# Hybrid decoder layer step: LRU, attention, memory branches, then gated FFN

A Trainium2 kernel in Tile, and a series of changes to it. Each change is traced through the code, then its result is given.

Most weights are streamed by `W`, most fp32 operands are split into an F32R high part and a remainder, and `mm3` forms a product from three matmuls into a PSUM bank. Large tiles share 42 SBUF slots of tag `s`, granted at first write in code order. Side work is written as generators in two lanes, which `pump` advances between matmul groups and `drain` runs to the end. After the branches, nine token tiles pass the output projection and `post_mix`, `put_ops` builds 28 operand tiles from `h2` for the up-projection, and the down-projection adds six groups into `acc` before `tail_out` stores the result. Tracked reads and writes of each tile, DRAM tiles included, become the semaphore waits between engines and DMAs.

## The inputs

The reference program's inputs, by name, type and shape:

~~~text
x_prompt: float32 [1, 1024, 1024]
x_sample: float32 [8, 8, 1024]
mem_prompt: float32 [1, 256, 1024]
cache_k: float32 [1, 20, 128, 8, 2, 64]
cache_v: float32 [1, 20, 128, 8, 128]
page_table: int32 [8, 2]
cache_mem_k: float32 [1, 8, 256, 4, 256]
cache_mem_v: float32 [1, 8, 256, 4, 256]
state_lru_h: float32 [1, 8, 1024]
state_lru_conv: float32 [1, 8, 3, 1024]
state_ffn_conv: float32 [1, 8, 2, 6144]
g_pre_mix: float32 [1, 1024]
w_in: float32 [1, 1024, 9216]
w_lru_conv: float32 [1, 4, 1024]
b_lru_conv: float32 [1, 1024]
w_rg_a: float32 [1, 8, 128, 128]
b_rg_a: float32 [1, 1024]
w_rg_i: float32 [1, 8, 128, 128]
b_rg_i: float32 [1, 1024]
lru_lambda: float32 [1, 1024]
lambda_q1: float32 [1, 64]
lambda_k1: float32 [1, 64]
lambda_q2: float32 [1, 64]
lambda_k2: float32 [1, 64]
g_subln: float32 [1, 128]
g_mem: float32 [1, 1024]
w_mem_kv: float32 [1, 1024, 2048]
w_br_lru: float32 [1, 1024, 1024]
w_br_attn: float32 [1, 1024, 1024]
w_br_mem: float32 [1, 1024, 1024]
w_out: float32 [1, 1024, 1024]
g_post_mix: float32 [1, 1024]
g_pre_ffn: float32 [1, 1024]
w_up: float32 [1, 1024, 6144]
w_ffn_conv: float32 [1, 3, 6144]
b_ffn_conv: float32 [1, 6144]
w_down: float32 [1, 3072, 1024]
g_post_ffn: float32 [1, 1024]
~~~

## The kernel

This version passes the check below. Parts that the changes do not touch are left out, as marked.

~~~python
from collections import deque
from contextlib import ExitStack
import concourse.bass as bass
import concourse.tile as tile
from concourse import mybir
from concourse._compat import with_exitstack
F32 = mybir.dt.float32
F32R = mybir.dt.float32r
I32 = mybir.dt.int32
AF = mybir.ActivationFunctionType
ALU = mybir.AluOpType
AX = mybir.AxisListType.X
D = 1024
NC = 8
TP = 1024
TS = 64
T = TP + TS
NB = 8
NH = 8
NMH = 4
NFF = 24
GROUPS = ((0, 384), (384, 384), (768, 320))
EPS = 1e-6
NEG = -1e30
LAM_INIT = 0.8 - 0.6 * 1.0
SLOT = 1088
NSLOT = 42
NFG = 4
PRAW = 3
PSP = 2
PRT = 2
LX2 = 3
LX1 = 0
OS = (2, 3, 4, 4, 4)
TB = 10
RA = (1.7, 0.9)
RV = (1.7, 0.9)
RC = (1.6, 1.4)
RG = (1.0, 2.0)
RH = (1.5, 1.5)
SUM = 3
BC = 5
NY1 = 1
AVL = 6
LT = 3
YT = 8
WD = 4
XD = 5
RU = (1.5, 2.0)
NYF = 4
RP = 1.0
OPA = 2
NP1 = 2
LAG0 = 3
RB = (1.0, 1.0)
NY2 = 1
RO = 1.5
MD = 2
RD = 2.0
RF = 0.5
@with_exitstack
def layer_step(ctx: ExitStack, tc: tile.TileContext, a: dict, outs: list):
    nc = tc.nc
    pe, act, dve, pool, sp = nc.tensor, nc.scalar, nc.vector, nc.gpsimd, nc.sync
    cpool = ctx.enter_context(tc.tile_pool(name="const", bufs=1))
    spool = ctx.enter_context(tc.tile_pool(name="slots", bufs=NSLOT))
    mpool = ctx.enter_context(tc.tile_pool(name="small", bufs=1))
    ppool = ctx.enter_context(tc.tile_pool(name="psum", bufs=8, space=bass.MemoryType.PSUM))
    dpool = ctx.enter_context(tc.tile_pool(name="dram", bufs=1, space=bass.MemoryType.DRAM))
    uid = [0]
    def nm(p):
        uid[0] += 1
        return f"{p}{uid[0]}"
    def slot(shape=(128, T), dt=F32, name="s"):
        n = 1
        for d in shape[1:]:
            n *= d
        assert n <= SLOT
        return spool.tile(list(shape), dt, tag="s", name=nm(name))
    def bank(shape=(128, 512)):
        return ppool.tile(list(shape), F32, tag="b", bufs=8, name=nm("ps"))
    def tmp(n, dt=F32, bufs=TB):
        return mpool.tile([128, 384], dt, tag="t384", bufs=bufs, name=nm("t"))
    def tiny(n, bufs=24):
        return mpool.tile([128, 8], F32, tag="tiny", bufs=bufs, name=nm("y"))
    def const(shape, dt=F32, name="c"):
        return cpool.tile(list(shape), dt, name=nm(name))
    def f(x):
        return x.bitcast(F32)
# ... lines 90 to 92 left out
    def later(fn, delay=1):
        later_q.append([delay, fn])
    lanes = (deque(), deque())
    side = lanes[0]
    def tick():
        for e in list(later_q):
            e[0] -= 1
        while later_q and later_q[0][0] < 0:
            later_q.popleft()[1]()
    def advance(lane):
        for gen in list(lane):
            try:
                tail = next(gen)
            except StopIteration:
                lane.remove(gen)
                continue
            if not tail:
                break
    credit = [0.0, 0.0]
    def pump(*rates, tk=True):
        if tk:
            tick()
        for i, r in enumerate(rates):
            credit[i] += r
            while credit[i] >= 1.0:
                credit[i] -= 1.0
                advance(lanes[i])
    def drain(which=(0, 1)):
        while any(lanes[i] for i in which):
            tick()
            for i in which:
                advance(lanes[i])
    last_mm = [None]
    def load(dst, src):
        ins = sp.dma_start(dst, src)
        if last_mm[0] is not None:
            tc.add_manual_dep(ins.ins, last_mm[0].ins.name,
                              mybir.DependencyInfo(mybir.DependencyClass.NoSync, mybir.DependencyReason.SCHED_ONLY),
                              reason="queue order")
    def split(src, hi, lo, on_lo=None):
        act.copy(hi, src)
        (on_lo or dve).tensor_tensor(lo, src, f(hi), ALU.subtract)
    def mm3(ps, lh, ll, rh, rl, start, stop):
        pe.matmul(ps, lhsT=lh, rhs=rh, start=start, stop=False)
        pe.matmul(ps, lhsT=lh, rhs=rl, start=False, stop=False)
        last_mm[0] = pe.matmul(ps, lhsT=ll, rhs=rh, start=False, stop=stop)
# ... lines 139 to 150 left out
    def cols(w, c0, width=128, k0=0, kn=8):
        return (w[k0 * 128:(k0 + kn) * 128, c0:c0 + width].rearrange("(k p) m -> p k m", p=128),
                [128, kn, width])
    class Stream:
        def __init__(self):
            self.specs = []
            self.raw = {}
            self.hl = {}
            self.i = 0
        def load(self, i):
            if i < len(self.specs) and i not in self.raw and i not in self.hl:
                src, shape = self.specs[i][1]
                t = slot(shape, F32, "wr")
                load(t, src)
                self.raw[i] = t
        def split(self, i):
            if i < len(self.specs) and i not in self.hl:
                self.load(i)
                t = self.raw.pop(i)
                shape = self.specs[i][1][1]
                hi = slot(shape, F32R, "wh")
                lo = slot(shape, F32R, "wl")
                (dve.tensor_copy if i == 1 else act.copy)(hi, t)
                eng = dve if self.specs[i][0][0] in ("mkv", "o") and i % 2 else pool
                eng.tensor_tensor(lo, t, f(hi), ALU.subtract)
                self.hl[i] = (hi, lo)
        def get(self, key):
            i = self.i
            assert self.specs[i][0] == key, (self.specs[i][0], key)
            self.split(i)
            self.i += 1
            return self.hl.pop(i)
        def ahead(self, raw=2, sp_=1, end=None):
            n = raw + sp_ if end is None else max(0, min(raw + sp_, end - self.i))
            for j in range(min(sp_, n)):
                self.split(self.i + j)
            for j in range(sp_, n):
                self.load(self.i + j)
    W = Stream()
    w_in = a["w_in"][0]
# ... lines 191 to 193 left out
    OFF = dict(x=0, y=D, q=2 * D, k=3 * D, v=4 * D, c=5 * D, g=6 * D)
    def add(key, spec):
        W.specs.append((key, spec))
    for p in range(8):
        for kb in range(2):
            add(("mkv", p, kb), cols(w_mkv, p * 256, 256, kb * 4, 4))
    for c in range(NC):
        add(("y", c), cols(w_in, OFF["y"] + c * 128))
        add(("x", c), cols(w_in, OFF["x"] + c * 128))
    def add_br(b, wname, lag):
        for j in range(NC + lag):
            if j < NC:
                add(("g", b, j), cols(w_in, OFF["g"] + b * D + j * 128))
            if j >= lag:
                add(("b", b, j - lag), cols(a[wname][0], (j - lag) * 128))
    LAG = 2
    LRU_LAG = 3
    add_br(0, "w_br_lru", LAG0)
    for hp in range(4):
        for h in (2 * hp, 2 * hp + 1):
            add(("q", h), cols(w_in, OFF["q"] + h * 128))
            add(("k", h), cols(w_in, OFF["k"] + h * 128))
            if h % 2 == 0:
                for kb in range(2):
                    add(("v", hp, kb), cols(w_in, OFF["v"] + hp * 256, 256, kb * 4, 4))
    for c in range(NC):
        add(("c", c), cols(w_in, OFF["c"] + c * 128))
    add_br(1, "w_br_attn", NC)
    add_br(2, "w_br_mem", LAG)
    O_START = len(W.specs)
    for k in range(NC):
        add(("o", k), cols(a["w_out"][0], 0, D, k, 1))
    NG = NFF // NFG
# ... lines 227 to 232 left out
    PV = {}
    NPV = [0, 0]
    small = deque()
    def put_small(n):
        for _ in range(n):
            if small:
                sp.dma_start(*small.popleft())
    for i, keys in enumerate((("g_mem", "g_pre_mix"),
                              ("b_lru_conv", "w_lru_conv", "b_rg_a", "b_rg_i", "lru_lambda", "g_post_mix",
                               "g_pre_ffn", "g_post_ffn", "g_subln"))):
        for key in keys:
# ... lines 244 to 256 left out
    for i, key in enumerate(("lambda_q1", "lambda_k1", "lambda_q2", "lambda_k2")):
        small.append((lrow[:, i, :], a[key].to_broadcast([128, 64])))
    strow = slot([32, 1024], name="strow")
    small.append((strow[0:8, :], a["state_lru_h"].rearrange("o b d -> (o b) d")))
# ... lines 261 to 263 left out
    for t in range(2):
        m = slot([128, D], name="mt")
        sp.dma_start(m, a["mem_prompt"][0, t * 128:(t + 1) * 128, :])
        memtok.append(m)
        put_small(1)
    W.load(0)
    W.load(1)
    tiles = [(t, 128) for t in range(8)] + [(8, 64)]
    gtiles = (tiles[0:3], tiles[3:6], tiles[6:9])
    xin = {}
    def load_x(gi):
        for t, n in gtiles[gi]:
            x = slot([128, D], name="xt")
            src = a["x_prompt"][0, t * 128:(t + 1) * 128, :] if t < 8 else \
                a["x_sample"].rearrange("b t d -> (b t) d")
            sp.dma_start(x[:n], src)
            xin[t] = x
            put_small(2)
# ... lines 282 to 289 left out
    def tok_rstd(t, n, ss_col):
        junk = slot([128, D], name="junk")
        act.activation(out=junk[:n], in_=t[:n], func=AF.Square, accum_out=ss_col)
        v = tiny(1)
        pool.tensor_scalar(out=v[:n, 0:1], in0=ss_col, scalar1=1.0 / D, scalar2=EPS, op0=ALU.mult, op1=ALU.add)
        r = tiny(1)
        pool.tensor_tensor(r[:n, 0:1], v[:n, 0:1], mhalf[:n, 0:1], ALU.pow)
        return r
    def bcast_cols(parts):
        ps = bank()
        o = 0
        for ap, n in parts:
            pe.transpose(ps[:, o:o + n], in_=ap.to_broadcast([n, 128]), identity=ident[:n, :n])
            o += n
        return ps, o
    pv = [const([128, 16], name="pv0"), const([128, NPV[1]], name="pv1")]
    def put_params(i):
        ps = bank()
        n = NPV[i]
        pe.transpose(ps[:, 0:n], in_=rows[i][0:n, :], identity=ident[:n, :n])
        act.copy(pv[i], ps[:, 0:n])
    def P(key, c=0):
        i, o = PV[key]
        return pv[i][:, o + c:o + c + 1]
# ... lines 314 to 402 left out
    def dense(wh, wl, ah, al, g, nk=8, rate=()):
        g0, gn = GROUPS[g]
        ps = bank()
        for k in range(nk):
            if k == nk // 2:
                pump(*[r / 2 for r in rate], tk=False)
            mm3(ps[:, 0:gn], wh(k), wl(k), ah[k][:, g0:g0 + gn], al[k][:, g0:g0 + gn], k == 0, k == nk - 1)
        return ps
    def unit(key, evac, ah=hh, al=hl, gs=(0, 1, 2), rate=(1.0,), raw=2, w=None):
        wh, wl = w or W.get(key)
        for n, g in enumerate(gs):
            ps = dense(lambda k: wh[:, k, :], lambda k: wl[:, k, :], ah, al, g, rate=rate)
            evac(g, ps)
            if n == 0:
                W.ahead(raw)
            pump(*[r / 2 for r in rate])
# ... lines 419 to 429 left out
    mk_d = [dpool.tile([128, 2, 256], F32, name=f"mkd{h}") for h in range(NMH)]
    mv_d = [dpool.tile([128, 2, 256], F32, name=f"mvd{h}") for h in range(NMH)]
    def mem_tail(p, kv):
        ps = bank([128, 2, 256])
        for dc in range(2):
            for t in range(2):
                pe.transpose(ps[:, dc, t * 128:(t + 1) * 128], in_=kv[:, t, dc * 128:(dc + 1) * 128], identity=ident)
        kt = slot([128, 2, 256], name="mkt")
        act.copy(kt, ps)
        act.dma_start(mk_d[p], kt)
# ... lines 440 to 476 left out
    def finish():
        drain()
        for e in list(later_q):
            e[1]()
        later_q.clear()
# ... lines 482 to 489 left out
    XP = 3 + TP
# ... lines 491 to 494 left out
    def spad(hist):
        return mpool.tile([128, NB, 11], F32, tag="spad", bufs=6, name=nm("sp"))[:, :, 0:8 + hist]
    def evac_pad(pad, sv, hist, g, ps):
        g0, gn = GROUPS[g]
        n = min(gn, TP - g0)
        act.copy(pad[:, hist + g0:hist + g0 + n], ps[:, 0:n])
        if g == 2:
            act.copy(sv[:, :, hist:], ps[:, n:n + TS].rearrange("p (b t) -> p b t", b=NB))
    def s3(x):
        return x[:, TP:T].rearrange("p (b t) -> p b t", b=NB)
    def conv(pad, sv, hist, out, wcol, bcol, g0=0, g1=T):
        n = min(g1, TP)
        for j in range(hist + 1):
            for o, i in ((out[:, g0:n], pad[:, j + g0:j + n]), (s3(out), sv[:, :, j:j + 8]))[:2 if g1 == T else 1]:
                if j == 0:
                    dve.tensor_scalar(out=o, in0=i, scalar1=wcol(0), scalar2=bcol, op0=ALU.mult, op1=ALU.add)
                else:
                    dve.scalar_tensor_tensor(out=o, in0=i, scalar=wcol(j), in1=o, op0=ALU.mult, op1=ALU.add)
# ... lines 513 to 578 left out
        def put():
            sp.dma_start(o_lhp[0, 0:1, :], o[0:1, :])
            sp.dma_start(o_lhs[0], o[1:9, :])
            sp.dma_start(o_lcp[0, 0], o[9:12, :])
            sp.dma_start(o_lcs.rearrange("o b j d -> (o b j) d"), o[12:36, :])
# ... lines 584 to 587 left out
        def evac_y(g, ps, y=y):
            g0, gn = GROUPS[g]
            act.activation(out=y[:, g0:g0 + gn], in_=ps[:, 0:gn], func=AF.Gelu_apprx_tanh)
# ... lines 591 to 600 left out
    ms_d = [[dpool.tile([128, T], F32, name=f"msd{b}_{j}") for j in range(NC)] for b in range(2)]
    mh = [None] * NC
    ml = [None] * NC
    def branch(b, loader, rate, on_m, lag=LAG):
        sig = {}
        sig_d = [dpool.tile([128, T], F32, name=f"sgd{b}_{j}") for j in range(NC)] if lag > 4 else None
        bh = [None] * NC
        bl = [None] * NC
        for j in range(NC + lag):
            if j < NC:
                s = slot(name="sig")
                def evac_g(g, ps, s=s):
                    g0, gn = GROUPS[g]
                    act.activation(out=s[:, g0:g0 + gn], in_=ps[:, 0:gn], func=AF.Sigmoid)
                if j == 0:
                    side.append(loader(bh, bl))
                unit(("g", b, j), evac_g, rate=rate, raw=1 if j < lag or b else 2)
                if sig_d:
                    later(lambda j=j, s=s: sp.dma_start(sig_d[j], s))
                else:
                    sig[j] = s
            if j == lag - 1:
                drain()
            if j >= lag:
                jj = j - lag
                if sig_d:
                    s = slot(name="sig")
                    load(s, sig_d[jj])
                else:
                    s = sig.pop(jj)
                if b > 0:
                    mi = slot(name="mi")
                    load(mi, ms_d[b - 1][jj])
                def evac_b(g, ps, s=s):
                    g0, gn = GROUPS[g]
                    dve.tensor_tensor(s[:, g0:g0 + gn], s[:, g0:g0 + gn], ps[:, 0:gn], ALU.mult)
                    if b > 0:
                        dve.tensor_tensor(s[:, g0:g0 + gn], s[:, g0:g0 + gn], mi[:, g0:g0 + gn], ALU.add)
                unit(("b", b, jj), evac_b, ah=bh, al=bl, rate=rate, raw=1 if b else 2)
                on_m(jj, s)
    def spill_m(b):
        return lambda j, s: later(lambda: sp.dma_start(ms_d[b][j], s))
    def split_tile(src):
        hi = slot((128, T), F32R, "bh")
        lo = slot((128, T), F32R, "bl")
        split(src, hi, lo)
        return hi, lo
# ... lines 648 to 656 left out
    br_d = [[dpool.tile([128, T], F32, name=f"brd{b}_{h}") for h in range(NH)] for b in range(2)]
# ... lines 658 to 662 left out
    QK = {}
    VV = {}
    QKS = slot([128, 2, NH, TS], name="QKS")
    vs_d = [dpool.tile([TS, 256], F32, name=f"vsd{i}") for i in range(NH // 2)]
    def put_br(b, c, cs, src):
        def go():
            sp.dma_start(br_d[b][c][:, cs], src)
            done[b][c] += cs.stop - cs.start
        later(go)
    def load_br(b):
        def gen(bh, bl):
            raw = {}
            for c in range(NC + 1):
                if c < NC:
                    while done[b][c] < T:
                        yield True
                    raw[c] = slot(name="brl")
                    load(raw[c], br_d[b][c])
                    yield True
                if c:
                    bh[c - 1], bl[c - 1] = split_tile(raw.pop(c - 1))
                    yield True
        return gen
# ... lines 686 to 722 left out
    def subln_sums(sq, n):
        ps = bank()
        nt = (n + 127) // 128
        for i in range(nt):
            m = min(128, n - i * 128)
            pe.matmul(ps[0:m, i:i + 1], lhsT=sq[:, i * 128:i * 128 + m], rhs=ones[:, 0:1], start=True, stop=True)
        return ps
# ... lines 730 to 740 left out
    def attn(h):
# ... lines 742 to 746 left out
        for t in range(7 + AVL + BC):
# ... lines 748 to 791 left out
            if t < 8:
                qt = t
                L = 128 * (qt + 1)
# ... lines 795 to 871 left out
    def sattn(h):
        sq = mpool.tile([128, NB, 32], F32, tag="sq", bufs=2, name=nm("sq"))
        vs = mpool.tile([TS, 128], F32, tag="vs", bufs=2, name=nm("vs"))
# ... lines 875 to 879 left out
        K, V, KT, PR, AT, OS = {}, {}, {}, {}, {}, {}
        ost = mpool.tile([128, TS], F32, tag="ost", bufs=2, name=nm("ost"))
# ... lines 882 to 937 left out
        def out(bg):
            ps = bank()
            pe.transpose(ps[:, 0:128], in_=OS.pop(bg)[:, 0:128], identity=ident)
            dve.tensor_scalar(out=ost[:, bg * 32:(bg + 1) * 32].rearrange("p (b q) -> p b q", b=4),
                              in0=ps[:, 0:128].rearrange("p (b x) -> p b x", b=4)[:, :, 0:8],
                              scalar1=gsub, scalar2=None, op0=ALU.mult)
# ... lines 944 to 971 left out
    for hp in range(4):
        for h in (2 * hp, 2 * hp + 1):
            qq = [slot([128, TP], F32R, "qq") for _ in range(2)]
            ql = [slot([128, TP], F32R, "ql") for _ in range(2)]
            HALF = (slice(0, 64), slice(64, 128))
# ... lines 977 to 988 left out
            def k_out(h, g, kt):
# ... lines 990 to 999 left out
                def put():
                    sp.dma_start(kp_v[g0:g0 + nt * 128, h * 128:(h + 1) * 128].rearrange("(i p) m -> p i m", p=128),
                                 ko[:, 0:nt * 128].rearrange("p (i m) -> p i m", m=128))
                    if g == 2:
                        sp.dma_start(ks_v[:, h * 128:(h + 1) * 128], ko[0:TS, nt * 128:(nt + 1) * 128])
                later(put)
            def evac_k(g, ps):
# ... lines 1007 to 1022 left out
            if h % 2 == 0:
                v_chunks(hp)
            lanes[1].append(sattn(h))
    MQ = {}
    MSQ = {}
# ... lines 1028 to 1031 left out
    def load_mkv(hm):
        t = slot([128, 2, 512], name="mraw")
        load(t[:, 0, :], mk_d[hm].rearrange("p a b -> p (a b)"))
        load(t[:, 1, :], mv_d[hm].rearrange("p a b -> p (a b)"))
        mraws[hm] = t
    def mem_attn(hm):
        q = [MQ.pop(2 * hm + i) for i in range(2)]
        mkh = slot([128, 2, 2, 256], F32R, "mkvh")
        mkl = slot([128, 2, 2, 256], F32R, "mkvl")
        split(mraws.pop(hm).rearrange("p x (a b) -> p x a b", a=2), mkh, mkl, pool)
        yield False
        yield False
# ... lines 1044 to 1046 left out
        for t in range(8):
            if 4 <= t:
# ... lines 1049 to 1058 left out
                if p % 2 == 1:
                    for vc in range(2):
                        put_br(1, 2 * hm + vc, slice((p - 1) * 256, (p + 1) * 256), om[:, vc, :])
            if 2 <= t < 6:
                p = t - 2
# ... lines 1064 to 1069 left out
                tl = slot([128, 2, 256], F32R, "ptl")
                split(ps, th, tl)
                pts[p] = (th, tl)
            if t < 4:
# ... lines 1074 to 1091 left out
    def smem(hm):
        q = MSQ[hm // 2][:, hm % 2]
        K, V, KT, PR, PT, OS = {}, {}, {}, {}, {}, {}
        ost = mpool.tile([128, 2, TS], F32, tag="ost2", bufs=2, name=nm("ost"))
        def load_m(bg, src):
            ts_ = [slot([128, 2, 2, 256], name="mpg") for _ in range(2)]
            for i in range(2):
                for b in range(2):
                    load(ts_[i][:, b], src[4 * bg + 2 * i + b, :, hm, :].rearrange("(g p) d -> p g d", p=128))
            return ts_
        def trans(bg):
# ... lines 1103 to 1165 left out
        for vc in range(2):
            put_br(1, 2 * hm + vc, slice(TP, T), ost[:, vc, :])
    for c in range(NC):
        qh, ql = slot([128, TP], F32R, "cqh"), slot([128, TP], F32R, "cql")
        if c % 2 == 0:
            load_mkv(c // 2)
        def evac_c(g, ps):
            g0, gn = GROUPS[g]
            n = min(gn, TP - g0)
            split(ps[:, 0:n], qh[:, g0:g0 + n], ql[:, g0:g0 + n])
            if g == 2:
                act.copy(MSQ[c // 4][:, (c // 2) % 2, c % 2, :, 0:8], ps[:, n:n + TS].rearrange("p (b q) -> p b q", b=NB))
        unit(("c", c), evac_c, rate=RC, raw=1)
        MQ[c] = (qh, ql)
        if c % 2 == 1:
            side.append(mem_attn(c // 2))
            lanes[1].append(smem(c // 2))
    branch(1, load_br(0), RG, spill_m(1), NC)
    ms2 = dpool.tile([D, T], F32, name="ms2")
    ms2_v = ms2.rearrange("(k p) t -> p k t", p=128)
    G0, G1, G2 = (slice(g0, g0 + gn) for g0, gn in GROUPS)
    ORDER = (0, 3, 1, 4, 2, 5, 6, 7, 8)
    NTOK = [n for t, n in tiles]
    mt = {}
    def m_slots(t):
        mt[t] = (slot([128, NC, 128], F32R, "mh"), slot([128, NC, 128], F32R, "ml"))
    def m_load(t):
        n = NTOK[t]
        m_slots(t)
        load(f(mt[t][1])[:, :, 0:n], ms2_v[:, :, t * 128:t * 128 + n])
    def m_split(t):
        n = NTOK[t]
        hi, lo = mt[t]
        split(f(lo)[:, :, 0:n], hi[:, :, 0:n], lo[:, :, 0:n])
    def final_m(j, s):
        def store():
            sp.dma_start(ms2[j * 128:(j + 1) * 128, :], s)
        later(store) if j < NC - 1 else store()
        for t in ORDER[0:MD]:
            if j == 0:
                m_slots(t)
            hi, lo = mt[t]
            c = slice(t * 128, (t + 1) * 128)
            split(s[:, c], hi[:, j, :], lo[:, j, :])
        if j >= 4:
            for k in range(*((0, 1), (1, 2), (2, 3), (3, 4))[j - 4]):
                W.split(O_START + k)
        if j == 5:
            xrow(ORDER[0])
            sp.dma_start(gB, a["g_post_mix"].to_broadcast([128, D]))
    xrows = {}
    def xrow(t):
        n = NTOK[t]
        xrows[t] = slot([128, D], name="xr")
        load(xrows[t][0:n], a["x_prompt"][0, t * 128:t * 128 + n, :] if t < 8 else a["x_sample"].rearrange("b t d -> (b t) d"))
    gB = slot([128, D], name="gB")
    branch(2, load_br(1), RH, final_m)
    x2_d = dpool.tile([T, D], F32, name="x2d")
    ssq = {}
    def add_sq(key, src, gn):
        sq = tmp(gn)
        act.activation(out=sq[:, 0:gn], in_=src, func=AF.Square)
        if key not in ssq:
            ssq[key] = sq
        else:
            dve.tensor_tensor(ssq[key][:, 0:gn], ssq[key][:, 0:gn], sq[:, 0:gn], ALU.add)
    opt = {}
    h2x = [None] * NC
    h2 = []
    h2_n = [0]
    def opslot(name, p):
        if (name, p) not in opt:
            opt[name, p] = slot((128, T), F32R, "bop")
        return opt[name, p]
    def osplit(name, p, src, eng=None):
        x = opslot(name, p)
        split(src, x[:, G0], x[:, G1], eng)
    def tok_norm(ss, n):
        v = tiny(2)
        dve.tensor_tensor(v[0:n, 0:1], ss[0:n, 0:1], ss[0:n, 1:2], ALU.add)
        dve.tensor_scalar(out=v[0:n, 0:1], in0=v[0:n, 0:1], scalar1=1.0 / D, scalar2=EPS, op0=ALU.mult, op1=ALU.add)
        pool.tensor_tensor(v[0:n, 1:2], v[0:n, 0:1], mhalf[0:n, 0:1], ALU.pow)
        return v[0:n, 1:2]
    def post_mix(t, pss):
        n = NTOK[t]
        x = xrows.pop(t)
        y = slot([128, D], name="oy")
        half = [slice(512 * i, 512 * i + 512) for i in range(2)]
        ss = tiny(4)
        for i in range(2):
            act.activation(out=y[0:n, half[i]], in_=pss[i][0:n], func=AF.Square, accum_out=ss[0:n, i:i + 1])
        r = tok_norm(ss, n)
        yield False
        for i in range(2):
            dve.scalar_tensor_tensor(out=y[0:n, half[i]], in0=pss[i][0:n], scalar=r, in1=gB[0:n, half[i]],
                                     op0=ALU.mult, op1=ALU.mult)
        dve.tensor_tensor(x[0:n], x[0:n], y[0:n], ALU.add)
        ss2 = tiny(4)
        for i in range(2):
            act.activation(out=y[0:n, half[i]], in_=x[0:n, half[i]], func=AF.Square, accum_out=ss2[0:n, i:i + 1])
        r2 = tok_norm(ss2, n)
        yield False
        act.activation(out=y[0:n], in_=x[0:n], func=AF.Copy, scale=r2)
        load(x2_d[t * 128:t * 128 + n, :], x[0:n])
        yield False
        yield False
        for i in range(2):
            ps = bank([128, 4, 128])
            for q in range(4):
                pe.transpose(ps[:, q, 0:n], in_=y[0:n, i * 512 + q * 128:i * 512 + (q + 1) * 128], identity=ident[0:n, 0:n])
            for q in range(4):
                j = 4 * i + q
                o = h2[j][:, t * 128:t * 128 + n]
                if q % 2:
                    act.activation(out=o, in_=ps[:, q, 0:n], func=AF.Copy, scale=P("g_pre_ffn", j))
                else:
                    dve.tensor_scalar(out=o, in0=ps[:, q, 0:n], scalar1=P("g_pre_ffn", j), scalar2=None, op0=ALU.mult)
            yield False
        h2_n[0] += 1
    def put_ops():
        def b(kb, half, p):
            return h2[4 * kb + p][:, (G0, G1)[half]]
        while h2_n[0] < 6:
            yield True
        for kb in range(2):
            for p in range(4):
                osplit(("B11", "B21")[kb], p, b(kb, 0, p))
                yield False
        ts_ = []
        for p in range(4):
            dve.tensor_tensor(b(0, 0, p), b(0, 1, p), b(0, 0, p), ALU.subtract)
            t = tmp(384)[:, 0:384]
            dve.tensor_tensor(t, b(1, 1, p), b(0, 0, p), ALU.subtract)
            dve.tensor_tensor(b(0, 1, p), b(1, 1, p), b(0, 1, p), ALU.subtract)
            dve.tensor_tensor(b(1, 0, p), t, b(1, 0, p), ALU.subtract)
            ts_.append(t)
            yield False
        for p in range(4):
            osplit("T2", p, ts_[p])
        for name, kb, half in (("T3", 0, 1), ("T1", 0, 0), ("T4", 1, 0), ("B22", 1, 1)):
            yield False
            for p in range(4):
                osplit(name, p, b(kb, half, p))
        yield False
        while h2_n[0] < 9:
            yield True
        for j in range(NC):
            hi = opslot("B21" if j >= 4 else "B11", j % 4)[:, G2]
            lo = opslot("T2" if j >= 4 else "T1", j % 4)[:, G2]
            h2x[j] = (hi, lo)
            split(h2[j][:, G2], hi, lo)
            if j % 2:
                yield False
    def dense_x(wh, wl, xs, gn, nk, ps=None, first=True, last=True):
        ps = ps or bank()
        for k in range(nk):
            mm3(ps[:, 0:gn], wh(k), wl(k), *xs(k), first and k == 0, last and k == nk - 1)
        return ps
    sfc = a["state_ffn_conv"].rearrange("o b j d -> (o b j) d")
    fcs_v = o_fcs.rearrange("o b j d -> (o b j) d")
    acc = [None] * NC
    ffh = {}
    ffl = {}
    FS = {}
    FO = {}
    FW = NFG * 128
# ... lines 1332 to 1334 left out
    ff_d = [dpool.tile([128, T], F32, name=f"ffd{j}") for j in range(NFF)]
    def load_fs(j):
        t = tmp(256)
        sp.dma_start(t[0:16, 0:256].rearrange("p (s c) -> p s c", s=2), sfc_v[:, :, j * 128:(j + 1) * 128])
        def put():
            ps = bank()
            for s in range(2):
                pe.transpose(ps[:, s * 16:(s + 1) * 16], in_=t[0:16, s * 128:(s + 1) * 128], identity=ident[:16, :16])
            FS[j] = mpool.tile([128, 2, 16], F32, tag="fs", bufs=6, name=nm("fs"))
            act.copy(FS[j], ps[:, 0:32].rearrange("p (s r) -> p s r", s=2))
        return put
    def put_fo(j, fo):
# ... lines 1347 to 1351 left out
        def put():
            x = ft[:, 0:256].rearrange("p (s c) -> p s c", s=2)
            sp.dma_start(fcp_v[:, :, j * 128:(j + 1) * 128], x[0:2])
            sp.dma_start(fco_v[:, :, j * 128:(j + 1) * 128], x[2:18])
        later(put)
    def ffn_tail(j, pads):
        fo = mpool.tile([128, 2, 18], F32, tag="fo", bufs=6, name=nm("fo"))
# ... lines 1359 to 1372 left out
        dve.tensor_tensor(v, c, v, ALU.mult)
        later(lambda: sp.dma_start(ff_d[j], v))
        yield False
        put_fo(j, fo)
        yield False
    def pads_of(j, s):
        pad = slot([128, 2 + TP], name="up")
        sv = spad(2)
        pool.memset(pad[:, 0:2], 0.0)
        pool.tensor_copy(sv[:, :, 0:2], FS[j][:, s, :].rearrange("p (b j) -> p b j", b=NB))
        return pad, sv
    xtl, ytl, sct, ptl = {}, {}, {}, {}
    def pieces(g):
        g0, gn = GROUPS[g]
        return [(i, min(128, gn - i * 128)) for i in range((gn + 127) // 128)]
    def put_tok(g, src, half, dst, eng):
        for i, n in pieces(g):
            ps = bank([128, 4, 128])
            for q in range(4):
                pe.transpose(ps[0:n, q, :], in_=src(4 * half + q)[:, i * 128:i * 128 + n], identity=ident)
            if dst is None:
                ptl[g, i] = ps
            else:
                eng(dst[g, i][0:n, half * 512:(half + 1) * 512], ps[0:n].rearrange("p a b -> p (a b)"))
    def tail_x(g):
        g0, gn = GROUPS[g]
        for i, n in pieces(g):
            xtl[g, i] = slot([128, D], name="xtl")
            load(xtl[g, i][0:n], x2_d[g0 + i * 128:g0 + i * 128 + n, :])
    def tail_evac(g, m, o):
        gn = GROUPS[g][1]
# ... lines 1404 to 1409 left out
    def tail_out(g, src):
        g0, gn = GROUPS[g]
        if g != 2:
            for _ in range(NYF):
                yield False
        put_tok(g, lambda j: src[j], 1, None, None)
        rr = rstd_of(subln_sums(ssq.pop(("f", g)), gn), gn, D)
        for i, n in pieces(g):
            r = rr[i][0]
            y, x = ytl[g, i], xtl[g, i]
            for half in (1, 0):
                c = slice(half * 512, half * 512 + 512)
                yh = ptl[g, i][0:n].rearrange("p a b -> p (a b)") if half else y[0:n, c]
                dve.scalar_tensor_tensor(out=y[0:n, c], in0=yh, scalar=r, in1=x[0:n, c], op0=ALU.mult, op1=ALU.add)
            t0 = g0 + i * 128
            dst = o_yp[0, t0:t0 + n, :] if t0 < TP else o_ys.rearrange("b t d -> (b t) d")
            sp.dma_start(dst, y[0:n])
        yield False
    def ff_prep(fg):
        ks = range(fg * NFG, (fg + 1) * NFG)
        for k in ks:
            ffl[k] = slot((128, T), F32R, "ffl")
        cuts = [slice(g0, g0 + gn) for g0, gn in GROUPS] if fg == 0 else [slice(0, T)]
        for cut in cuts:
            for k in ks:
                load(f(ffl[k])[:, cut], ff_d[k][:, cut])
                if len(cuts) == 1:
                    yield False
# ... lines 1438 to 1440 left out
        for cut in cuts:
            for k in ks:
                split(f(ffl[k])[:, cut], ffh[k][:, cut], ffl[k][:, cut])
                yield False
    items = [(j, n) for j in range(NP1) for n in ("A11", "A12")] + \
# ... lines 1446 to 1450 left out
    def raw_w(i):
        if i >= len(items):
            return
        j, n = items[i]
        key = j, n[-1] == "g"
        if key not in raws:
            raws[key] = []
            for s in range(2):
                src, shape = cols(w_up, s * 3 * D + j * 128)
                t = slot(shape, F32, "wr")
                load(t, src)
                raws[key].append(t)
        return raws[key]
    def prep_op(i):
        if i >= len(items) or i in wops:
            return
        j, n = items[i]
        gt, vl = (t.rearrange("p k m -> p (k m)") for t in raw_w(i))
        if n == "S2":
            sums_[j] = slot([128, 2, 512], name="ws")
        s1, s2 = (sums_[j][:, x] for x in range(2)) if j in sums_ else (None, None)
        lo_, hi_ = slice(0, 512), slice(512, 1024)
        if n == "S2":
            dve.tensor_tensor(s1, vl[:, lo_], vl[:, hi_], ALU.add)
            dve.tensor_tensor(s2, s1, gt[:, lo_], ALU.subtract)
        elif n == "S3":
            dve.tensor_tensor(gt[:, lo_], gt[:, lo_], vl[:, lo_], ALU.subtract)
        elif n == "S4":
            dve.tensor_tensor(gt[:, hi_], gt[:, hi_], s2, ALU.subtract)
        src = dict(A11=gt[:, lo_], A12=gt[:, hi_], A21=vl[:, lo_], A22=vl[:, hi_], S1=s1, S2=s2,
                   S3=gt[:, lo_], S4=gt[:, hi_])[n[0:3]]
        w = slot([128, 2, 4, 128], F32R, "wop")
        split(src, w[:, 0].rearrange("p k m -> p (k m)"), w[:, 1].rearrange("p k m -> p (k m)"), pool)
        wops[i] = w
        if n in ("S4", "A22g"):
            del raws[j, n[-1] == "g"]
        if n == "S4":
            del sums_[j]
    wo = [W.get(("o", k)) for k in range(NC)]
    h2 += [slot(name="h2") for _ in range(NC)]
    xrow(ORDER[1])
    for i, t in enumerate(ORDER):
        n = NTOK[t]
        if i + 1 >= MD and i + 1 < 9 and ORDER[i + 1] not in mt:
            m_load(ORDER[i + 1])
        if i + 2 >= MD and i + 2 < 9:
            m_load(ORDER[i + 2])
        hi, lo = mt.pop(t)
        pss = [bank() for _ in range(2)]
        for k in range(NC):
            wh, wl = wo[k]
            for c in range(2):
                o, cs = pss[c][0:n], slice(512 * c, 512 * c + 512)
                pe.matmul(o, lhsT=hi[:, k, 0:n], rhs=wh[:, 0, cs], start=(k == 0), stop=False)
                pe.matmul(o, lhsT=hi[:, k, 0:n], rhs=wl[:, 0, cs], start=False, stop=False)
                last_mm[0] = pe.matmul(o, lhsT=lo[:, k, 0:n], rhs=wh[:, 0, cs], start=False, stop=(k == NC - 1))
            if k == 2 and i + 2 < 9:
                xrow(ORDER[i + 2])
            if k == 3 and i + 1 >= MD and i + 1 < 9:
                m_split(ORDER[i + 1])
            if i == 8 and k == 0:
                raw_w(0)
                fsput = {q: load_fs(q) for q in range(NP1)}
            if k % 2:
                pump(RO, RO)
        lanes[0].append(post_mix(t, pss))
        if i == 5:
            lanes[1].append(put_ops())
    del wo, hi, lo
    prep_op(0)
    prep_op(1)
    blk = {}
    def piece(w, rhs, gn, ps, first, last):
        return dense_x(lambda k: w[:, 0, k, :], lambda k: w[:, 1, k, :], rhs, gn, 4, ps, first, last)
    def op_rhs(name):
        def rhs(k):
            x = opt[name, k]
            return x[:, G0], x[:, G1]
        return rhs
    def g2_rhs(half):
        return lambda k: h2x[4 * half + k]
    for j in range(NP1):
        fsput.pop(j)()
    def gates2(s):
        s["pg"] = s.get("pg") or pads_of(s["j"], 0)
        return s["pg"]
    def vals2(s):
        s["pv"] = s.get("pv") or pads_of(s["j"], 1)
        return s["pv"]
    for i, (j, n) in enumerate(items):
        if n == "S2" and j == 0:
            while ("B22", 3) not in opt:
                pump(1.0, 1.0)
        if n == "A11g" and j == 0:
            drain()
        if n == "A11":
            blk[j] = dict(j=j)
        s = blk[j]
        with_g = j >= NP1
        prep_op(i)
        w = wops.pop(i)
        if n == "A11":
            ps = piece(w, op_rhs("B11"), 384, None, True, True)
            s["p1"] = tmp(384)[:, 0:384]
            act.copy(s["p1"], ps[:, 0:384])
        elif n == "A12":
            ps = piece(w, op_rhs("B21"), 384, None, True, True)
            dve.tensor_tensor(gates2(s)[0][:, 2:2 + 384], s["p1"], ps[:, 0:384], ALU.add)
        elif n == "S2":
# ... lines 1560 to 1581 left out
        prep_op(i + OPA)
        if n in ("A11", "A12", "A22") and with_g:
            pump(RP, RP)
        if n[-1] == "g" or with_g and n[0] == "A":
            half = int(n[2]) - 1
            if n[1] == "1":
                if half == 0:
                    s["g"] = piece(w, g2_rhs(0), 320, None, True, False)
                else:
                    piece(w, g2_rhs(1), 320, s["g"], False, True)
                    evac_pad(*gates2(s), 2, 2, s.pop("g"))
            else:
                if half == 0:
                    s["v"] = piece(w, g2_rhs(0), 320, None, True, False)
                else:
                    piece(w, g2_rhs(1), 320, s["v"], False, True)
                    evac_pad(*vals2(s), 2, 2, s.pop("v"))
        if n == "A22g" or n == "S4" and with_g:
            side.append(ffn_tail(j, (s["pg"], s["pv"])))
            del blk[j]
        if n in ("A12", "A11g"):
            raw_w(next((q for q in range(i, len(items)) if items[q][0] != j or (items[q][1][-1] == "g") != (n[-1] == "g")),
                       len(items)))
        if n == "S3" and NP1 <= j + 1 < NFF:
            fsput[j + 1] = load_fs(j + 1)
        if n == "S4" and j + 1 in fsput:
            fsput.pop(j + 1)()
        if n == "A22" and j == NFF - 1:
            lanes[1].append(ff_prep(0))
            W.ahead(1, 1)
        pump(RP, RP)
    drain((1,))
    for fg in range(NG):
        if fg + 1 < NG:
            lanes[1].append(ff_prep(fg + 1))
        fh = [ffh.pop(fg * NFG + k) for k in range(NFG)]
        fl = [ffl.pop(fg * NFG + k) for k in range(NFG)]
        last = fg == NG - 1
        if last:
            W.ahead(1, WD)
            tail_x(0)
            tail_x(1)
        if fg == 0:
            acc = [slot(name="acc") for _ in range(NC)]
        for p in range(3 if last else 1):
            for m2 in range(4):
                wh, wl = W.get(("d", fg, p, m2))
                for i in range(2):
                    m = 2 * m2 + i
                    for g in ((p,) if last else (0, 1, 2)):
                        g0, gn = GROUPS[g]
                        ps = dense(lambda k: wh[:, k, i * 128:(i + 1) * 128], lambda k: wl[:, k, i * 128:(i + 1) * 128],
                                   fh, fl, g, NFG)
                        o = acc[m][:, g0:g0 + gn]
                        if fg == 0:
                            act.copy(o, ps[:, 0:gn])
                        else:
                            dve.tensor_tensor(o, o, ps[:, 0:gn], ALU.add)
                        if last:
                            add_sq(("f", g), o, gn)
                            tail_evac(g, m, o)
                        if i == 0 and g == (p if last else 0):
                            W.ahead()
                        pump(RD, RF)
            if last:
                side.append(tail_out(p, dict(sct)))
                if p == 0:
                    tail_x(2)
        if not last:
            drain((1,))
    finish()
_OUTS = [((1, 1024, 1024), 'float32'), ((8, 8, 1024), 'float32'),
         ((1, 1, 1024, 8, 2, 64), 'float32'), ((1, 1, 1024, 8, 128), 'float32'),
         ((1, 1, 256, 4, 256), 'float32'), ((1, 1, 256, 4, 256), 'float32'),
         ((1, 1, 1024), 'float32'), ((1, 1, 3, 1024), 'float32'), ((1, 1, 2, 6144), 'float32'),
         ((1, 8, 8, 8, 2, 64), 'float32'), ((1, 8, 8, 8, 128), 'float32'),
         ((1, 8, 1024), 'float32'), ((1, 8, 3, 1024), 'float32'), ((1, 8, 2, 6144), 'float32')]
_INS = ['x_prompt', 'x_sample', 'mem_prompt', 'cache_k', 'cache_v', 'page_table', 'cache_mem_k', 'cache_mem_v',
        'state_lru_h', 'state_lru_conv', 'state_ffn_conv',
        'g_pre_mix', 'w_in', 'w_lru_conv', 'b_lru_conv', 'w_rg_a', 'b_rg_a', 'w_rg_i', 'b_rg_i', 'lru_lambda',
        'lambda_q1', 'lambda_k1', 'lambda_q2', 'lambda_k2', 'g_subln', 'g_mem', 'w_mem_kv',
        'w_br_lru', 'w_br_attn', 'w_br_mem', 'w_out', 'g_post_mix',
        'g_pre_ffn', 'w_up', 'w_ffn_conv', 'b_ffn_conv', 'w_down', 'g_post_ffn']
def kernel(**inputs):
# ... lines 1666 to 1672 left out
    for name in _INS:
        arr = _np.ascontiguousarray(inputs[name])
        arrays[f"in_{name}_dram"] = arr
        args[name] = nc.dram_tensor(f"in_{name}_dram", arr.shape, _mybir.dt.from_np(arr.dtype), kind="ExternalInput").ap()
    for i, (shape, dtype) in enumerate(_OUTS):
        dt = _mybir.dt.from_np(_np.dtype(dtype))
        outs.append(nc.dram_tensor(f"out_{i}_dram", shape, dt, kind="ExternalOutput").ap())
# ... lines 1680 to 1684 left out
~~~

## The check

Each version is built for the chip and then run in the instruction-level simulator with its race detector on. The run must end, and the outputs must be finite and agree with the reference within bounds. A version can fail by a data race (a PSUM bank conflict among them), a semaphore race, a deadlock, NaN or inf, wrong values, a read of memory that it has not written, or a refusal by the build. The simulator fills memory that was never written with NaN and refuses most reads of bytes that still belong to an earlier tile. Tile gives a tile its slot at its first write; tiles of one tag take their slots in the order in which the code first writes them, while other ready work may be reordered; a deadlock over slots is found when the kernel is built.

## Change 1, to the kernel above

~~~diff
--- before.py
+++ after.py
@@ -56,6 +56,7 @@
 NY2 = 1
 RO = 1.5
 MD = 2
+YTR = 3
 RD = 2.0
 RF = 0.5
 @with_exitstack
@@ -1201,24 +1202,28 @@
         def store():
             sp.dma_start(ms2[j * 128:(j + 1) * 128, :], s)
         later(store) if j < NC - 1 else store()
-        for t in ORDER[0:MD]:
-            if j == 0:
-                m_slots(t)
-            hi, lo = mt[t]
-            c = slice(t * 128, (t + 1) * 128)
-            split(s[:, c], hi[:, j, :], lo[:, j, :])
-        if j >= 4:
-            for k in range(*((0, 1), (1, 2), (2, 3), (3, 4))[j - 4]):
+        if j >= 5:
+            for t in ORDER[0:MD]:
+                c = slice(t * 128, (t + 1) * 128)
+                if j == 5:
+                    m_slots(t)
+                    load(f(mt[t][1])[:, 0:5, :], ms2_v[:, 0:5, c])
+                hi, lo = mt[t]
+                if j == 7:
+                    split(f(lo)[:, 0:5, :], hi[:, 0:5, :], lo[:, 0:5, :])
+                split(s[:, c], hi[:, j, :], lo[:, j, :])
+            for k in (2 * (j - 5), 2 * (j - 5) + 1):
                 W.split(O_START + k)
         if j == 5:
+            gBx.append(slot([128, D], name="gB"))
+            sp.dma_start(gBx[0], a["g_post_mix"].to_broadcast([128, D]))
             xrow(ORDER[0])
-            sp.dma_start(gB, a["g_post_mix"].to_broadcast([128, D]))
     xrows = {}
     def xrow(t):
         n = NTOK[t]
         xrows[t] = slot([128, D], name="xr")
         load(xrows[t][0:n], a["x_prompt"][0, t * 128:t * 128 + n, :] if t < 8 else a["x_sample"].rearrange("b t d -> (b t) d"))
-    gB = slot([128, D], name="gB")
+    gBx = []
     branch(2, load_br(1), RH, final_m)
     x2_d = dpool.tile([T, D], F32, name="x2d")
     ssq = {}
@@ -1232,10 +1237,12 @@
     opt = {}
     h2x = [None] * NC
     h2 = []
+    h2g = []
     h2_n = [0]
+    o_done = []
     def opslot(name, p):
         if (name, p) not in opt:
-            opt[name, p] = slot((128, T), F32R, "bop")
+            opt[name, p] = slot((128, T), F32R, f"bop_{name}_{p}_")
         return opt[name, p]
     def osplit(name, p, src, eng=None):
         x = opslot(name, p)
@@ -1257,7 +1264,7 @@
         r = tok_norm(ss, n)
         yield False
         for i in range(2):
-            dve.scalar_tensor_tensor(out=y[0:n, half[i]], in0=pss[i][0:n], scalar=r, in1=gB[0:n, half[i]],
+            dve.scalar_tensor_tensor(out=y[0:n, half[i]], in0=pss[i][0:n], scalar=r, in1=gBx[0][0:n, half[i]],
                                      op0=ALU.mult, op1=ALU.mult)
         dve.tensor_tensor(x[0:n], x[0:n], y[0:n], ALU.add)
         ss2 = tiny(4)
@@ -1267,15 +1274,15 @@
         yield False
         act.activation(out=y[0:n], in_=x[0:n], func=AF.Copy, scale=r2)
         load(x2_d[t * 128:t * 128 + n, :], x[0:n])
-        yield False
-        yield False
+        for _ in range(YTR):
+            yield True
         for i in range(2):
             ps = bank([128, 4, 128])
             for q in range(4):
                 pe.transpose(ps[:, q, 0:n], in_=y[0:n, i * 512 + q * 128:i * 512 + (q + 1) * 128], identity=ident[0:n, 0:n])
             for q in range(4):
                 j = 4 * i + q
-                o = h2[j][:, t * 128:t * 128 + n]
+                o = h2[j][:, t * 128:t * 128 + n] if t < 6 else h2g[j][:, (t - 6) * 128:(t - 6) * 128 + n]
                 if q % 2:
                     act.activation(out=o, in_=ps[:, q, 0:n], func=AF.Copy, scale=P("g_pre_ffn", j))
                 else:
@@ -1288,6 +1295,8 @@
         while h2_n[0] < 6:
             yield True
         for kb in range(2):
+            while kb and not o_done:
+                yield True
             for p in range(4):
                 osplit(("B11", "B21")[kb], p, b(kb, 0, p))
                 yield False
@@ -1313,7 +1322,7 @@
             hi = opslot("B21" if j >= 4 else "B11", j % 4)[:, G2]
             lo = opslot("T2" if j >= 4 else "T1", j % 4)[:, G2]
             h2x[j] = (hi, lo)
-            split(h2[j][:, G2], hi, lo)
+            split(h2g[j], hi, lo)
             if j % 2:
                 yield False
     def dense_x(wh, wl, xs, gn, nk, ps=None, first=True, last=True):
@@ -1488,6 +1497,9 @@
             del sums_[j]
     wo = [W.get(("o", k)) for k in range(NC)]
     h2 += [slot(name="h2") for _ in range(NC)]
+    for _ in range(3):
+        x = slot(name="h2g")
+        h2g += [x[:, 320 * q:320 * q + 320] for q in range(3)]
     xrow(ORDER[1])
     for i, t in enumerate(ORDER):
         n = NTOK[t]
@@ -1510,13 +1522,15 @@
                 m_split(ORDER[i + 1])
             if i == 8 and k == 0:
                 raw_w(0)
+                lanes[1].append(put_ops())
                 fsput = {q: load_fs(q) for q in range(NP1)}
             if k % 2:
                 pump(RO, RO)
         lanes[0].append(post_mix(t, pss))
-        if i == 5:
-            lanes[1].append(put_ops())
     del wo, hi, lo
+    o_done.append(1)
+    while ("B21", 3) not in opt:
+        pump(1.0 if h2_n[0] < 6 else 0.0, 1.0)
     prep_op(0)
     prep_op(1)
     blk = {}
@@ -1540,7 +1554,7 @@
     for i, (j, n) in enumerate(items):
         if n == "S2" and j == 0:
             while ("B22", 3) not in opt:
-                pump(1.0, 1.0)
+                pump(0.0, 1.0)
         if n == "A11g" and j == 0:
             drain()
         if n == "A11":
@@ -1620,7 +1634,6 @@
         if last:
             W.ahead(1, WD)
             tail_x(0)
-            tail_x(1)
         if fg == 0:
             acc = [slot(name="acc") for _ in range(NC)]
         for p in range(3 if last else 1):
@@ -1645,8 +1658,8 @@
                         pump(RD, RF)
             if last:
                 side.append(tail_out(p, dict(sct)))
-                if p == 0:
-                    tail_x(2)
+                if p < 2:
+                    tail_x(p + 1)
         if not last:
             drain((1,))
     finish()
~~~

This change writes group 2 of the normalised rows to new h2g tiles, delays the writes of mt and the B21 operands, moves the start of put_ops, and spaces out the tail_x loads. Two things are to be checked: whether the NSLOT slots can be granted in first-write order around o_done, and whether rows 0:5 of ms2 are stored before final_m loads them.

`put_ops` joins `lanes[1]` at `i == 8`, where the four pumps give six advances: four split B11, two meet `while kb and not o_done`. At the fourth B11 the code has 16 `wo` tiles, 8 `h2`, 3 `h2g`, `gBx[0]`, 2 of `mt`, 3 `xr` and `oy`, 2 raw weights and 4 B11: 39 of 42. B21 comes after `o_done.append(1)`, when every reader of `wo` is already coded. At the last B22, `h2[0:7]` have had their last read: 28 operands, `h2[7]`, 3 `h2g`, 4 raw, 2 pads, `ws` and 2 `wop` make 41. The last `xr` leaves through `x2_d`, without B22; the last `oy` is still held and makes it 42 of 42.

`final_m(4, s)` queues its store with delay 1, so it runs on the second tick. Two units of three ticks each stand before `final_m(5, s)`, so rows 0:5 are stored first in code. The Trainium skill's DMA page says a shared queue does not order such a pair; the tracked dependency on `ms2` supplies the wait. Rows 5 to 7 are split directly.

Verdict: it passes the check.

Result: the version passed the check.

## Change 2, to the kernel above

~~~diff
--- before.py
+++ after.py
@@ -1620,7 +1620,6 @@
         if last:
             W.ahead(1, WD)
             tail_x(0)
-            tail_x(1)
         if fg == 0:
             acc = [slot(name="acc") for _ in range(NC)]
         for p in range(3 if last else 1):
@@ -1645,8 +1644,8 @@
                         pump(RD, RF)
             if last:
                 side.append(tail_out(p, dict(sct)))
-                if p == 0:
-                    tail_x(2)
+                if p < 2:
+                    tail_x(p + 1)
         if not last:
             drain((1,))
     finish()
~~~

This change issues tail_x(1) after the first pass of the last down-projection group and tail_x(2) after the second, instead of before and after the first. Two things are to be checked: whether every xtl tile is loaded before the tail_out that reads it, and whether the slots those loads take can be freed by work that does not wait on them.

`tail_x(0)` stands before the passes and `tail_x(p + 1)` after pass `p` for `p < 2`, so group `g` is loaded in code before pass `g` begins. The reader `y, x = ytl[g, i], xtl[g, i]` is in `tail_out(p)`, a generator appended after pass `p`. Three groups of three pieces give nine keys, each loaded once, and the tracked write makes the DVE read wait for its DMA.

Before pass 0 the slots hold `acc` 8, `fh` and `fl` 8, four weight pairs with one raw 9, and `xtl` 3: 28 of 42. After pass 0 `W.ahead()` has left one pair and two raws, so 8 + 8 + 4 and six `xtl` make 26, with three `ytl` 29. Pass 1 pumps eight times at `RD = 2.0`, 16 advances, and `tail_out(0)` needs `NYF` 4 and two more. Its reads of `xtl[0, i]` are thus coded before `tail_x(2)` and touch no later `xtl` tile, so those three slots come back without waiting on the new loads.

Verdict: it passes the check.

Result: the version passed the check.

## Change 3, on top of change 1

~~~diff
--- before.py
+++ after.py
@@ -1274,8 +1274,8 @@
         yield False
         act.activation(out=y[0:n], in_=x[0:n], func=AF.Copy, scale=r2)
         load(x2_d[t * 128:t * 128 + n, :], x[0:n])
-        for _ in range(YTR):
-            yield True
+        yield False
+        yield False
         for i in range(2):
             ps = bank([128, 4, 128])
             for q in range(4):
~~~

This change replaces the YTR yields of True in post_mix with two yields of False, so a waiting generator holds back those behind it in lanes[0]. Two things are to be checked: whether the pss banks and the y and x slots are released before later first writes depend on them, and whether h2_n counts only tiles whose h2 columns are written.

Each `post_mix` yields False six times and ends on its seventh call, where `advance` goes on to the next generator. No yield depends on a condition, so none can hold the lane for ever. A trip gives `lanes[0]` six advances, so one generator ends per trip and the backlog does not grow. `pss` is last read in the second call, one trip after its matmuls: two pairs and two transpose banks make six of eight. `x` is last read by `load(x2_d[...], x[0:n])` in the third call, `y` by the transposes of the sixth. At `i == 8` 16 `wo`, 8 `h2`, 3 `h2g`, `gBx[0]`, 2 of `mt`, 3 `xr` and `oy`, 2 raw and 4 B11 make 39 of 42.

`h2_n[0] += 1` follows both halves, hence all eight `j`. Strict order makes a count of 6 mean `ORDER[0:6]`, tiles 0 to 5, which are columns 0:768 of `h2`. A count of 9 adds the three tiles in `h2g`, and `drain()` at `A11g` completes that before `g2_rhs` is read.

Verdict: it passes the check.

Result: the version passed the check.

## Change 4, on top of change 1

~~~diff
--- before.py
+++ after.py
@@ -1322,7 +1322,7 @@
             hi = opslot("B21" if j >= 4 else "B11", j % 4)[:, G2]
             lo = opslot("T2" if j >= 4 else "T1", j % 4)[:, G2]
             h2x[j] = (hi, lo)
-            split(h2g[j], hi, lo)
+            split(h2[j][:, G2], hi, lo)
             if j % 2:
                 yield False
     def dense_x(wh, wl, xs, gn, nk, ps=None, first=True, last=True):
~~~

This change makes the last loop of put_ops split h2[j][:, G2] in place of h2g[j]. Two things are to be checked: whether the columns G2 of each h2 tile have been written with the last three token tiles when split reads them, and whether the slots still suffice with h2 held until that read.

`post_mix` picks its target by `h2[j][:, t * 128:t * 128 + n] if t < 6 else h2g[j][...]`. Tiles 0 to 5 fill columns 0:768 of `h2[j]`; tiles 6, 7 and 8 put their 128 + 128 + 64 columns into `h2g[j]`. The in-place subtractions of `put_ops` touch only G0 and G1, again 0:768. G2 is `slice(768, 1088)`, so 320 columns of each `h2` tile are never written. `while h2_n[0] < 9` does not help, because its last three counts stand for rows in `h2g`.

The slots are shared under tag `s`. An earlier full-width tile, such as a "bl" half from `split_tile`, used all 1088 columns, and the bytes of 768:1088 still belong to it. The first split, `j == 0`, reads them in `act.copy(hi, src)`, and the read is refused. On a chip the up-projection for tokens 768 to 1087 would take foreign data too.

The slots themselves do not block: the new splits of `h2[0:4]` write only B11 and T1, already granted, so these tiles can leave without B22.

Verdict: it reads memory that it has not written, or goes out of bounds.

Result: the version read memory that it had not written, or went out of bounds.

~~~text
RuntimeError: Attempt to read data for sbuf tensor h22789_17769 (id: 1763) accessed memory that's potentially conflicting with
  - bl2662_16441 (line 80, id: 1678)
~~~

## Change 5, on top of change 1

~~~diff
--- before.py
+++ after.py
@@ -1634,6 +1634,7 @@
         if last:
             W.ahead(1, WD)
             tail_x(0)
+            tail_x(1)
         if fg == 0:
             acc = [slot(name="acc") for _ in range(NC)]
         for p in range(3 if last else 1):
@@ -1658,8 +1659,8 @@
                         pump(RD, RF)
             if last:
                 side.append(tail_out(p, dict(sct)))
-                if p < 2:
-                    tail_x(p + 1)
+                if p == 0:
+                    tail_x(2)
         if not last:
             drain((1,))
     finish()
~~~

This change issues tail_x(1) together with tail_x(0) at the start of the last down-projection group, and tail_x(2) after its first pass. Two things are to be checked: whether the slots hold the xtl tiles of groups 0 and 1 beside acc, the ffh and ffl tiles and the weights, and whether each xtl tile is loaded before its tail_out reads it.

At the head of the last group `acc` holds 8 slots and `fh` and `fl` 2 · `NFG` = 8. `W.ahead(1, WD)` splits four weights into pairs and loads one more: 9. `tail_x(0)` and `tail_x(1)` take three pieces each: 6. That is 31 of 42, or 32 while a split still holds its raw tile. The operands and the eight tiles of the group before have their last matmuls earlier in code, so their slots come back without these loads. After pass 0 four weights have been taken by `W.get`, and `W.ahead()` has left one pair and two raws: 8 + 8 + 4 and nine `xtl` make 29, with three `ytl` 32.

`tail_out(p)` is appended after pass `p` and reads `xtl[g, i]` for `g = p` only. Groups 0 and 1 are loaded before pass 0, and group 2 after pass 0, two passes ahead of `tail_out(2)`. The keys differ by group, so no load replaces another's entry, and the tracked write makes each DVE read wait for its DMA.

Verdict: it passes the check.

Result: the version passed the check.
